# A change to a kernel

A Trainium2 kernel in raw Bass. Each change is traced through the code before it is run; then its result is given, and at the end why.

## The inputs

From the reference program:

~~~python
D_MODEL = 1024
BATCH = 1
SEQ = 512
DEPTH = 4
CHUNK = 64
N_MIXERS = 3
CONV_A_WIDTH = 31
CONV_C_WIDTH = 3
SGU_BLOCK = 128
SGU_HEADS = 8
SGU_WIDTH = 2 * D_MODEL
SGU_GROUP = SGU_WIDTH // SGU_HEADS
D_FF = -(-8 * D_MODEL // (3 * 256)) * 256
D_PLE = 256
ALPHA = (2 * DEPTH) ** 0.25
BETA = (8 * DEPTH) ** -0.25
LN_EPS = 1e-5
N_A = (DEPTH + 2) // 3
N_B = (DEPTH + 1) // 3
N_C = DEPTH // 3
kernel_name = "interleaved_conv_sgu_shortconv_deepnorm_trunk"
_drawn_inputs = setup_inputs
def setup_inputs(seed: int = 0) -> dict:
    key = jax.random.key(seed)
    ks = jax.random.split(key, 32)
    f32 = jnp.float32
    def nrm(k, shape, scale):
        return jax.random.normal(k, shape, f32) * scale
    D, E = D_MODEL, SGU_WIDTH
    return {
        "x": nrm(ks[0], (BATCH, SEQ, D), 1.0),
        "p": nrm(ks[1], (DEPTH, BATCH, SEQ, D_PLE), 1.0),
        "a_w_pw1": nrm(ks[2], (N_A, D, 2 * D), D ** -0.5),
        "a_b_pw1": nrm(ks[3], (N_A, 2 * D), 0.02),
        "a_w_dw": nrm(ks[4], (N_A, CONV_A_WIDTH, D), CONV_A_WIDTH ** -0.5),
        "a_b_dw": nrm(ks[5], (N_A, D), 0.02),
        "a_ln_g": 1.0 + nrm(ks[6], (N_A, D), 0.02),
        "a_ln_b": nrm(ks[7], (N_A, D), 0.02),
        "a_w_pw2": nrm(ks[8], (N_A, D, D), BETA * D ** -0.5),
        "b_w_in": nrm(ks[9], (N_B, D, 2 * E), D ** -0.5),
        "b_b_in": nrm(ks[10], (N_B, 2 * E), 0.02),
        "b_ln_g": 1.0 + nrm(ks[11], (N_B, E), 0.02),
        "b_ln_b": nrm(ks[12], (N_B, E), 0.02),
        "b_w_s": nrm(ks[13], (N_B, SGU_HEADS, SGU_BLOCK, SGU_BLOCK), SGU_BLOCK ** -0.5),
        "b_b_s": 1.0 + nrm(ks[14], (N_B, SGU_HEADS, SGU_BLOCK), 0.02),
        "b_w_out": nrm(ks[15], (N_B, E, D), BETA * E ** -0.5),
        "c_w_in": nrm(ks[16], (N_C, D, 3 * D), D ** -0.5),
        "c_w_conv": nrm(ks[17], (N_C, CONV_C_WIDTH, D), CONV_C_WIDTH ** -0.5),
        "c_w_out": nrm(ks[18], (N_C, D, D), BETA * D ** -0.5),
        "ln1_g": 1.0 + nrm(ks[19], (DEPTH, D), 0.02),
        "ln1_b": nrm(ks[20], (DEPTH, D), 0.02),
        "ln2_g": 1.0 + nrm(ks[21], (DEPTH, D), 0.02),
        "ln2_b": nrm(ks[22], (DEPTH, D), 0.02),
        "ffn_w_gate": nrm(ks[23], (DEPTH, D, D_FF), D ** -0.5),
        "ffn_w_up": nrm(ks[24], (DEPTH, D, D_FF), D ** -0.5),
        "ffn_w_down": nrm(ks[25], (DEPTH, D_FF, D), BETA * D_FF ** -0.5),
        "ple_w_gate": nrm(ks[26], (DEPTH, D, D), D ** -0.5),
        "ple_w_proj": nrm(ks[27], (DEPTH, D_PLE, D), D_PLE ** -0.5),
        "ple_norm_g": 1.0 + nrm(ks[28], (DEPTH, D), 0.02),
    }
def setup_inputs(seed=0):
    import zlib
    import numpy as np
    out = dict(_drawn_inputs(seed))
    spreads = {}
    factors = {'a_b_pw1': 8.0,
     'a_b_dw': 8.0,
     'a_ln_g': 54.896,
     'a_ln_b': 55.532,
     'b_b_in': 8.0,
     'b_ln_g': 64.0,
     'b_ln_b': 64.0,
     'b_b_s': 64.0,
     'ple_norm_g': 3.228,
     'ln1_g': 3.374,
     'ln1_b': 3.429,
     'ln2_g': 3.327,
     'ln2_b': 3.459}
    for name, (base, spread) in spreads.items():
        noise = np.random.default_rng([zlib.crc32(name.encode()), seed]).standard_normal(out[name].shape)
        drawn = base * np.exp(spread * noise) if base else spread * noise
        out[name] = __import__('jax').numpy.asarray(drawn.astype(out[name].dtype))
    for name, factor in factors.items():
        out[name] = (out[name] * factor).astype(out[name].dtype)
    return out
~~~

## The kernel

This version passes the check below. Parts that the changes do not touch are left out, as marked.

~~~python
from contextlib import ExitStack
import concourse.bass as bass
from concourse import mybir
ALU = mybir.AluOpType
ACT = mybir.ActivationFunctionType
F32 = mybir.dt.float32
F32R = mybir.dt.float32r
P = 128
BANK = 512
D_MODEL = 1024
SEQ = 512
DEPTH = 4
CHUNK = 64
X_PIECES = ((0, 1), (1, 1), (2, 2), (4, 2), (6, 2))
TAPS_A = 31
# ... lines 16 to 28 stand in the diff
SGU_HEADS = 8
SGU_WIDTH = 2 * D_MODEL
# ... lines 31 to 34 left out
DT = D_MODEL // P
FT = D_FF // P
# ... lines 37 to 39 left out
UK = 2
RING = 6
TILES = 4
LEAD = 4
HALF = SEQ // 2
SKEW = 4
AHEAD = RING - SKEW
class Group:
    def __init__(self, stage, index, g, unit, units, mark):
        self.stage, self.index, self.g, self.unit, self.units, self.mark = stage, index, g, unit, units, mark
        self.tail_g, self.whole = g, None
# ... lines 51 to 54 left out
    def end(self):
        return self.mark + self.units - 1 + TILES
class Stage:
    def __init__(self, kind, layer, k_tiles):
        self.kind, self.layer, self.k_tiles = kind, layer, k_tiles
        self.groups = []
        self.src0 = self.gate0 = self.prod0 = self.norm = self.apply = self.out0 = None
def plan():
    stages, freed = [], {}
    at = {"unit": 0, "g": 0, "mark": 0, "x": DT, "gate": 0, "prod": 0, "halves": 0, "apply": 0, "whole": 0}
    def stage(kind, layer, k_tiles, n_groups, source=DT, skip=None, first=0):
# ... lines 66 to 105 left out
    def write(s, tiles=DT):
        s.out0 = at["x"]
        at["x"] += tiles
    for layer in range(DEPTH):
# ... lines 110 to 149 left out
ROW_TILES = -(-N_ROWS // P)
N_ROW_DMAS = sum((ROW0[_name] + _n * DT - 1) // P - ROW0[_name] // P + 1 for _name, _n in ROW_LIST)
def trunk(nc, ins, out):
    stages, totals, freed = plan()
# ... lines 154 to 157 left out
    with ctx:
# ... lines 159 to 167 left out
        w_hi, _ = sb("w_hi", RING * UK * BANK, F32R)
        xf, _ = sb("xf", DT * SEQ)
        a_hi, a_at = sb("a_hi", DT * SEQ, F32R)
        a_lo, _ = sb("a_lo", DT * SEQ, F32R)
# ... lines 172 to 174 left out
        h_hi, h_at = sb("h_hi", FT * SEQ, F32R)
        h_lo, _ = sb("h_lo", FT * SEQ, F32R)
        h_f32 = also("h_f32", 2 * FT * SEQ, F32, h_at)
        tmp, _ = sb("tmp", 6 * SEQ)
        mean, mean_at = sb("mean", SEQ)
        var, _ = sb("var", SEQ)
# ... lines 181 to 184 left out
        prm, _ = sb("prm", ROW_TILES * P)
        ident, _ = sb("ident", P)
        ones, _ = sb("ones", P)
        ones_r, _ = sb("ones_r", P, F32R)
        small, _ = sb("small", 128)
        assert base[0] <= nc.sbuf_usable_end, (base[0], nc.sbuf_usable_end)
        psum = ctx.enter_context(nc.psum_tensor("psum", [P, 8 * BANK], F32))
        raw_u = [raw[:, r * UK * BANK:(r + 1) * UK * BANK] for r in range(RING)]
        hi_u = [w_hi[:, r * UK * BANK:(r + 1) * UK * BANK] for r in range(RING)]
        lo_u = [w_lo[:, r * UK * BANK:(r + 1) * UK * BANK] for r in range(RING)]
        def tiles(t, m, n=1, width=SEQ):
            return t[:, m * width:(m + n) * width]
        def tile3(t, m, n, width=SEQ):
            return tiles(t, m, n, width).rearrange("p (n s) -> p n s", n=n)
        def many(ap, n):
            return ap.rearrange("p (o w) -> p o w", o=1).broadcast_to([P, n, ap.shape[1]])
        def bank(g, j, n=1):
            b = (g % 2) * TILES + j
            return psum[:, b * BANK:(b + n) * BANK]
# ... lines 204 to 235 left out
        HL = FT
# ... lines 237 to 239 left out
        CONV_Y = HL + 8
        PROJ, PROJ_SQ = DT, 0
        V_BIAS, ROW_SUM, B_S, W_T, W_S = HL + 10, HL + 14, HL + 16, HL + 18, HL + 20
# ... lines 243 to 249 left out
        SPLIT_HIGH = (CONV_Y + DT) * SEQ
        N_LOW = (HL * SEQ - SPLIT_LOW) // CW
# ... lines 252 to 258 stand in the diff
                return mean_var[:, 0:CW]
            if slot < N_LOW:
                at = SPLIT_LOW + slot * CW
                return h_hi[:, at:at + CW]
            at = SPLIT_HIGH - HL * SEQ + (slot - N_LOW) * CW
            return h_lo[:, at:at + CW]
        def by_phase(ap):
            return ap.rearrange("p (v q) -> p q v", q=2)
        def phased(ap):
# ... lines 268 to 279 stand in the diff
            return t[:, at:at + TILE_ROWS]
# ... lines 281 to 288 stand in the diff
            return tiles(tmp, n % 2), tiles(tmp, 2 + n % 2)
        def prm_taps(s):
            c = ROW0["a_w_dw"] + s.layer // 3 * TAPS_A * DT
            return prm[:, c:c + TAPS_A * DT]
        taps_hi = h_lo[:, TAPS_AT:TAPS_AT + TAPS_A * DT]
        taps_lo = h_f32[:, HL * SEQ + TAPS_AT + TAPS_A * DT:HL * SEQ + TAPS_AT + 2 * TAPS_A * DT]
        def diag(k, part):
            n, per = 2 * k + part, DT * SEQ // P
# ... lines 297 to 303 stand in the diff
            if f < MIX_FIRST:
                return tiles(h_lo, ROW_SUM - HL + f)
            return tiles(h_hi, f - MIX_FIRST) if f < MIX_FIRST + DT else tiles(h_lo, f - MIX_FIRST - DT)
# ... lines 307 to 313 stand in the diff
            return tile3(a_f32, TT * half, TT)[:, :, c:c + n * P]
        def out_bank(m):
            return stages[-1].groups[0 if m < TILES + 2 else 1].g, m % TILES if m < TILES else m % 2
        def out_psum(m0, n, t0=0, n_t=TT):
            g, c = out_bank(m0)
            return bank(g, t0, n_t).rearrange("p (t d) -> p t d", t=n_t)[:, :, c * P:(c + n) * P]
        used = []
# ... lines 321 to 326 stand in the diff
            return next(s for s in stages if s.kind == "ffn_in" and s.layer == layer)
# ... lines 328 to 333 stand in the diff
        x_hi_ready = sem("x_hi_ready")
# ... lines 335 to 365 left out
        diag_ready = sem("diag_ready")
# ... lines 367 to 371 left out
        conv_sums = sem("conv_sums")
# ... lines 373 to 380 stand in the diff
        proj_freed = sem("proj_freed")
# ... lines 382 to 426 left out
            def add(self, ins_):
                ins_.then_inc(self.s, 1)
                self.n += 1
            def settle(self, back=0):
                if self.n > back:
                    self.eng.wait_ge(self.s, self.n - back)
        def w_src(stage):
            L, k = stage.layer, stage.kind
            view = lambda ap: ap.rearrange("(a p) n -> p a n", p=P)
            if k == "conv_in":
                return view(ins["a_w_pw1"][L // 3]), ((0, 256), (D_MODEL, 256))
            if k == "sgu_u":
                return view(ins["b_w_in"][0]), ((0, 512),)
            if k == "sgu_v":
                return view(ins["b_w_in"][0]), ((SGU_WIDTH, 512),)
            if k == "short_in":
                return view(ins["c_w_in"][0]), ((D_MODEL, 256), (2 * D_MODEL, 256))
            if k == "short_gate":
                return view(ins["c_w_in"][0]), ((0, 512),)
            if k == "mixer_out":
                w = (ins["a_w_pw2"][L // 3], ins["b_w_out"][0], ins["c_w_out"][0])[L % 3]
                return view(w), ((0, 512),)
            if k == "ffn_out":
                return view(ins["ffn_w_down"][L]), ((0, 512),)
            if k == "ple_proj":
                return view(ins["ple_w_proj"][L]), ((0, 512),)
# ... lines 453 to 458 stand in the diff
                if u >= RING:
                    sp.wait_ge(*slot_freed(u))
# ... lines 461 to 478 stand in the diff
                sp.dma_start(x_in.rearrange("p (t d) -> p t d", t=TT)[:, :, columns],
                             ins["x"][0].rearrange("(t p) d -> p t d", p=P)[:, :, columns]).then_inc(x_landed[c], 16)
            def turn_phases(s, n):
                made, whole = turned(n)
                sp.wait_ge(phase_out, len(PHASED) * (s.layer // 3) + n + 1)
# ... lines 484 to 491 stand in the diff
                for name, n in ROW_LIST:
                    ap = ins[name]
                    ap = ap.rearrange("a b n -> (a b n)") if len(ap.shape) == 3 else ap.rearrange("a n -> (a n)")
                    rows = ap.rearrange("(r c) -> r c", c=P)
                    r, end = ROW0[name], ROW0[name] + n * DT
                    while r < end:
                        k = min(end, (r // P + 1) * P) - r
                        sp.dma_start(h_f32[r % P:r % P + k, CONV_Y * SEQ + (r // P) * P:CONV_Y * SEQ + (r // P + 1) * P],
                                     rows[r - ROW0[name]:r - ROW0[name] + k, :]).then_inc(row_landed, 16)
# ... lines 501 to 503 left out
            for s in stages:
                for grp in s.groups:
                    for ku in range(grp.units):
# ... lines 507 to 516 left out
                        if u + 1 < len(x_landed):
                            load_x(u + 1)
# ... lines 519 to 525 stand in the diff
                            sp.wait_ge(pe_done, s.groups[0].mark)
                            sp.dma_start(tiles(h_f32, V_BIAS, 4), ins["b_b_in"][0:1, SGU_WIDTH:2 * SGU_WIDTH]
                                         .broadcast_to([P, SGU_WIDTH])).then_inc(sgu_landed, 16)
                            sp.dma_start(tiles(h_f32, B_S, 2), ins["b_b_s"].rearrange("a h t -> a (h t)")
                                         .broadcast_to([P, SGU_HEADS * SGU_BLOCK])).then_inc(sgu_landed, 16)
                            sp.dma_start(tiles(h_f32, W_S, 2).rearrange("p (h s) -> p h s", h=SGU_HEADS),
                                         ins["b_w_s"][0].rearrange("h t s -> t h s")).then_inc(sgu_landed, 16)
            for part, (m0, n) in enumerate(OUT_PARTS):
                sp.wait_ge(*((out_copied, part + 1) if part < 2 else (out_last, 2)))
# ... lines 535 to 538 left out
        def _(pool):
# ... lines 540 to 544 left out
            pool.memset(rep, 0.0).then_inc(const_ready, 1)
            pool.wait_ge(const_ready, 4)
            for r in range(2):
                pool.affine_select(out=rep, in_=rep, compare_op=ALU.not_equal, fill=1.0,
# ... lines 549 to 554 stand in the diff
            def turn_x(m):
                pe.wait_ge(x_landed[next(c for c, (m0, n) in enumerate(X_PIECES) if m0 <= m < m0 + n)], 16)
                if m >= TILES:
                    pe.wait_ge(xf_ready, m - TILES + 1)
                for t in range(TT):
                    last = pe.transpose(bank(1, m % TILES)[:, t * P:(t + 1) * P],
                                        x_in[:, t * D_MODEL + m * P:t * D_MODEL + (m + 1) * P], ident[:, :])
                last.then_inc(x_t_done, 1)
# ... lines 563 to 581 left out
            def unit_by_k(s, grp, ku, waits, last=None, between=None):
                slot, by_token = (grp.unit + ku) % RING, s.kind == "sgu_v"
                first = grp.unit == 0
# ... lines 585 to 628 left out
            def source(s, k):
# ... lines 630 to 634 left out
                if s.kind == "mixer_out" and s.layer % 3 == 1:
                    _, t, m = u_tile(k)
# ... lines 637 to 650 left out
            def phase_tap(s, n, e):
                at = e % 2 * (CW // 2) + e // 2
                for w, x in ((0, 1), (1, 0), (0, 0)):
# ... lines 654 to 660 stand in the diff
                x_hi, x_lo = (conv_split(len(PHASED), part)[:, h * HALF + k:h * HALF + k + HALF] for part in range(2))
                pe.matmul(o, diag(k, 0), x_lo, start=(k == 0), stop=False)
# ... lines 663 to 683 stand in the diff
                        if n == len(PHASED) - 1 and e == CENTRE_AT:
                            take_half(s.taps_g + 1)
                            centre(s)
                    last.then_inc(taps_done, 1)
                pe.wait_ge(conv_lo_ready, len(SPLIT_TILES) * (c + 1))
                pe.wait_ge(phase_out, len(PHASED) * c + len(PHASED) - 1)
                for h in range(2):
                    o = hcol(taps_bank(s, h), h)
                    for part, (k0, k1) in enumerate(LAST_PARTS):
                        if h == 0:
                            pe.wait_ge(diag_ready, n_diags * c + n_diag + part + 1)
                        for k in range(k0, k1):
                            last = last_tap(k, o, h)
# ... lines 697 to 705 left out
            def stats_half(s, h):
# ... lines 707 to 714 left out
                last = pe.matmul(sum_z, ones[:, :], hcol(tiles(tmp, 5), h), start=True, stop=(h == 0))
                if h == 1:
                    pe.wait_ge(z_added, s.norm + 1)
                    for j in range(2):
                        last = pe.matmul(sum_z, ones[:, :], hcol(tiles(pair_sums, j), h), start=False, stop=(j == 1))
# ... lines 720 to 730 left out
            def starts(grp, k, j, h):
                first = k == (UK * (grp.units - SKEW) if grp.whole is not None else 0)
# ... lines 733 to 862 left out
            def turn_mix(s):
                take_half(s.table_g)
                pe.wait_ge(sgu_landed, 48)
                for h in range(SGU_HEADS):
                    last = pe.transpose(bank(s.table_g, 0, 2)[:, h * P:(h + 1) * P],
                                        tiles(h_f32, W_S, 2)[:, h * P:(h + 1) * P], ident[:, :])
                last.then_inc(ws_t_done, 1)
            def mix_rows(s):
                pe.wait_ge(ws_t_ready, 1)
                for i in range(2):
                    last = pe.matmul(bank(s.table_g, 2 + i), ones[:, :], tiles(h_f32, W_T + i), start=True, stop=True)
                last.then_inc(rowsum_done, 1)
            def mix(s, q):
# ... lines 876 to 878 left out
                for f in range(TILES * q, TILES * (q + 1)):
                    head = f * P // (SGU_WIDTH // SGU_HEADS)
                    for t in range(TT):
                        last = pe.matmul(bank(g, f % TILES)[:, t * P:(t + 1) * P], v[:, t, f * P:(f + 1) * P],
# ... lines 883 to 929 left out
        def _(act):
            own = Steps(act, act_step)
            def load_first(a, landed):
                view, columns = w_src(stages[0])
                dst = raw_u[0].rearrange("p (a n) -> p a n", a=UK)
                for i, (c, _) in enumerate(columns):
                    act.dma_start(dst[:, a, 256 * i:256 * (i + 1)], view[:, a, c:c + 256]).then_inc(landed, 16)
            load_first(0, first_landed)
# ... lines 938 to 945 stand in the diff
                    split(u)
                split_end[0] = max(end, split_end[0])
            act.copy(ones_r[:, :], ones[:, :]).then_inc(prm_ready, 1)
            act.wait_ge(first_landed, 32)
            act.copy(hi_u[0][:, 0:BANK], raw_u[0][:, 0:BANK]).then_inc(first_hi, 1)
            for m in range(DT):
                if m == 1:
                    act.wait_ge(raw_landed[0], 32)
                    act.copy(hi_u[0][:, BANK:2 * BANK], raw_u[0][:, BANK:2 * BANK]).then_inc(hi_ready, 1)
# ... lines 955 to 961 left out
            act.copy(prm[:, 0:N_ROWS], psum[:, TILES * BANK:TILES * BANK + N_ROWS]).then_inc(prm_ready, 1)
# ... lines 963 to 968 left out
                own.add(act.activation(small[:, 120:121], ones[:, 0:1], ACT.Sqrt))
# ... lines 970 to 979 stand in the diff
                i = u - s.groups[2].unit
                if i == 0:
# ... lines 982 to 987 left out
            def more_blocks(s, n, k0, k1):
                for k in range(k0, k1):
                    block_tap(s, n, k)
            def last_diags(s, part):
                c, m = s.layer // 3, DT - 1
                for k in range(*LAST_PARTS[part]):
                    act.activation(diag(k, 0), ident[:, :], ACT.Copy, scale=col("a_w_dw", c * TAPS_A + k, m))
                    ins_ = act.activation(diag(k, 1), ident[:, :], ACT.Copy, scale=taps_lo[:, k * DT + m:k * DT + m + 1])
                ins_.then_inc(diag_ready, 1)
            def conv_hi(s, i):
                x = conv_x[:, SPLIT_TILES[i], :]
                if i < len(PHASED):
                    act.copy(phased(conv_split(i, 0)), by_phase(x)).then_inc(conv_hi_ready, 1)
                else:
                    act.copy(conv_split(i, 0), x).then_inc(conv_hi_ready, 1)
            def phase_evict(s, n):
                act.wait_ge(taps_done, (len(PHASED) + 2) * (s.layer // 3) + n + 1)
# ... lines 1005 to 1011 stand in the diff
            def conv_begin(s, m, k):
                c = s.layer // 3
                act.activation(tiles(h_f32, CONV_Y + m), conv_x[:, m, k:k + SEQ], ACT.Identity,
                               bias=col("a_b_dw", c, m), scale=col("a_w_dw", c * TAPS_A + k, m)).then_inc(conv_begun, 1)
            def save_centre(s):
                act.wait_ge(centre_done, s.layer // 3 + 1)
                act.activation(mean[:, :], bank(s.taps_g + 1, 0), ACT.Copy, scale=2.0).then_inc(centre_saved, 1)
# ... lines 1019 to 1117 left out
            def epilogue(s, grp):
# ... lines 1119 to 1121 left out
                if s.kind == "conv_in":
                    for i in range(2):
                        act.wait_ge(pe_done, grp.tile(2 + i))
# ... lines 1125 to 1127 left out
                    if grp.index == 0:
                        act.copy(taps_hi, prm_taps(s)).then_inc(taps_hi_ready, 1)
                    if grp.index == 3:
                        act.wait_ge(pe_done, s.groups[-1].end())
# ... lines 1132 to 1159 stand in the diff
                if s.kind == "short_in":
                    act.wait_ge(pe_done, grp.tile(1))
                    act.copy(tiles(tmp, 2 * (g % 2), 2), bank(g, 0, 2)).then_inc(gate_ready, 1)
                if s.kind == "short_gate":
                    act.wait_ge(prod_ready, s.prod0 + grp.index + 1)
                    for m in range(TILES * grp.index, TILES * (grp.index + 1)):
                        act.copy(tiles(a_hi, m), tiles(h_f32, CONV_Y + m)).then_inc(x_hi_ready, 1)
# ... lines 1167 to 1207 left out
            def mixer_out(s):
                first, last = s.groups
# ... lines 1210 to 1249 left out
            for s in stages:
# ... lines 1251 to 1259 left out
                for grp in s.groups:
                    if s.kind == "conv_in" and grp.index > 0:
                        for u in range(split_end[0], grp.unit + grp.units + LEAD):
# ... lines 1263 to 1269 stand in the diff
                    split_to(grp.unit + grp.units + LEAD)
                    epilogue(s, grp)
            act.wait_ge(out_t_done, 2)
            act.copy(out_sb(*OUT_PARTS[1]), out_psum(*OUT_PARTS[1])).then_inc(out_copied, 1)
            act.wait_ge(out_t_done, 3)
            act.copy(out_sb(*OUT_PARTS[2])[:, 0:2], out_psum(*OUT_PARTS[2], 0, 2)).then_inc(out_last, 1)
        @block.vector
        def _(dve):
# ... lines 1278 to 1282 left out
            def weight_lo(u):
                dve.wait_ge(hi_ready, u + 1)
                dve.tensor_tensor(lo_u[u % RING], raw_u[u % RING], hi_u[u % RING].bitcast(F32), ALU.subtract)\
# ... lines 1286 to 1292 stand in the diff
            def first_weight_lo(a, ready, done):
                dve.wait_ge(ready, 1)
                part = slice(a * BANK, (a + 1) * BANK)
                dve.tensor_tensor(lo_u[0][:, part], raw_u[0][:, part], hi_u[0][:, part].bitcast(F32), ALU.subtract)\
# ... lines 1297 to 1312 left out
            def three(ap, n):
                return ap.rearrange("p (n s) -> p n s", n=n)
# ... lines 1315 to 1318 left out
                dve.tensor_tensor(ysum[:, :], tiles(tmp, 4), tiles(tmp, 5), ALU.add).then_inc(ysum_ready, 1)
            def conv_evict(s, h):
# ... lines 1321 to 1340 stand in the diff
            def conv_sums_of(s):
                c = s.layer // 3
                y = lambda m, n: tiles(h_f32, CONV_Y + m, n)
                sum_z, sum_sq, both = tiles(tmp, 5), tiles(tmp, 4), tiles(tmp, 4, 2)
                dve.wait_ge(centre_saved, c + 1)
                dve.tensor_tensor(three(y(0, 4), 4), three(y(0, 4), 4), many(mean[:, :], 4), ALU.subtract).then_inc(z_ready, 1)
                own.settle()
                dve.wait_ge(phase_placed, 2 * (c + 1))
                own.add(dve.tensor_tensor(three(y(4, 2), 2), three(y(4, 2), 2), many(mean[:, :], 2), ALU.subtract))
                own.add(dve.tensor_tensor(y(7, 1), y(7, 1), mean[:, :], ALU.subtract))
                dve.wait_ge(z_ready, 6 * c + 1)
# ... lines 1352 to 1358 stand in the diff
                own.add(dve.tensor_tensor(tiles(h_f32, 0, 2), tiles(h_f32, 0, 2), tiles(h_f32, 2, 2), ALU.add))
                dve.wait_ge(z_ready, 6 * c + 4)
                own.settle(back=1)
# ... lines 1362 to 1399 left out
            def conv_lo(s, i):
                dve.wait_ge(conv_hi_ready, len(SPLIT_TILES) * (s.layer // 3) + i + 1)
                lo, x, hi = conv_split(i, 1), conv_x[:, SPLIT_TILES[i], :], conv_split(i, 0).bitcast(F32)
                if i < len(PHASED):
                    lo, x, hi = phased(lo), by_phase(x), phased(hi)
                dve.tensor_tensor(lo, x, hi, ALU.subtract).then_inc(conv_lo_ready, 1)
# ... lines 1406 to 1482 left out
                dve.scalar_tensor_tensor(hcol(var, h), hcol(half_bank(s, h, 1), h if s.kind == "conv_in" else 0), EPS, hcol(var, h),
                                         ALU.add, ALU.subtract).then_inc(half_var, 1)
# ... lines 1485 to 1618 left out
            def convolve(s, m0, w_name, w0, first, end, taps, bias, fresh=True, lo_end_at=0):
                begun = s.kind == "conv_in" and m0 > 0 and fresh
                if begun:
                    dve.wait_ge(conv_begun, 3 * (s.layer // 3) + 2)
                for k in range(first, end):
                    if k > first and (k - first) % 3 == 0:
                        lo_to(min(lo_end[0] + 1, lo_end_at))
                    for m in (m0, m0 + 1) if k > first or not begun else ():
                        x = conv_x[:, m, PAD - taps + 1 + k:PAD - taps + 1 + k + SEQ]
                        y = tiles(h_f32, CONV_Y + m)
                        w = col(w_name, w0 + k, m)
                        own.settle(back=1)
                        if k == first and fresh and bias is not None:
                            own.add(dve.tensor_scalar(y, x, w, col(bias, s.layer // 3, m), ALU.mult, ALU.add))
                        elif k == first and fresh:
                            own.add(dve.tensor_scalar(y, x, w, None, ALU.mult))
                        else:
                            own.add(dve.scalar_tensor_tensor(y, x, w, y, ALU.mult, ALU.add))
            def tap_alone(s, m, k, y, fresh=False):
                x, w = conv_x[:, m, k:k + SEQ], col("a_w_dw", s.layer // 3 * TAPS_A + k, m)
                if fresh:
# ... lines 1640 to 1652 stand in the diff
                for i in range(2):
                    m = 2 * grp.index + i
                    ins_ = dve.scalar_tensor_tensor(conv_x[:, m, PAD:PAD + SEQ], bank(grp.g, i),
                                                    col("a_b_pw1", 2 * (s.layer // 3), m), tiles(gate, i),
                                                    ALU.add, ALU.mult)
# ... lines 1658 to 1676 left out
            def epilogue(s, grp):
# ... lines 1678 to 1692 left out
                if s.kind == "conv_in":
                    y = lambda m, n: tiles(h_f32, CONV_Y + m, n)
                    w = ("a_w_dw", s.layer // 3 * TAPS_A)
                    if grp.index == 0:
# ... lines 1697 to 1700 left out
                        ahead = s.groups[3].unit + s.groups[3].units + LEAD
# ... lines 1702 to 1704 left out
                    if grp.index == 2:
                        gated_input(s, s.groups[2])
                        ahead = s.groups[3].unit + s.groups[3].units + LEAD
# ... lines 1708 to 1710 left out
                        conv_lo(s, 1)
                        lo_more()
                        convolve(s, 0, *w, 24, TAPS_A, TAPS_A, "a_b_dw", fresh=False, lo_end_at=ahead)
                        own.settle()
# ... lines 1715 to 1729 stand in the diff
                        for k in range(TAPS_PE + 1, TAPS_A):
                            own.settle()
                            tap_alone(s, DT - 1, k, tiles(h_f32, CONV_Y + DT - 1))
                        conv_sums_of(s)
                        conv_norm(s)
                if s.kind == "short_gate":
                    own.settle()
                    y4 = tiles(h_f32, CONV_Y + TILES * grp.index, 4)
                    dve.wait_ge(pe_done, grp.end())
# ... lines 1739 to 1855 left out
    arrays, ins = {}, {}
# ... lines 1857 to 1859 left out
        ins[name] = nc.dram_tensor(f"in_{name}_dram", a.shape, mybir.dt.from_np(a.dtype), kind="ExternalInput").ap()
# ... lines 1861 to 1864 left out
~~~

## The check

Each version is built for the chip and then run in the instruction-level simulator with its race detector on. The run must end, and the outputs must be finite and agree with the reference within bounds. A version can fail by a data race, a semaphore race, a deadlock, NaN or inf, wrong values, a read of memory that it has not written, or a refusal by the build. The simulator fills memory that was never written with NaN and refuses most reads of bytes that still belong to an earlier tile. The race detector takes semaphore waits and drains, with what follows from them, as order. Queue order serves between TensorE's matmuls and transposes, except in the row-tile case below; on another engine it does not order a compute instruction's write after an earlier compute instruction's read, whatever the distance. It also counts as data races, when nothing orders them, two engines on one PSUM bank and 32-partition quadrant, reads included; two matmuls from different row tiles of one tiling mode into one bank and quadrant; and two Pool instructions in which different Q7 cores both read or both write the same 16 partitions, the cores being counted from each operand's start partition. A wait on an engine's compute instruction covers its earlier compute instructions. Most reads of SBUF or PSUM bytes last written under another tensor's name are refused, padding included.

## Change 1, to the kernel above

~~~diff
--- before.py
+++ after.py
@@ -16,13 +16,11 @@
 TAPS_C = 3
 TAPS_PE = 27
 LAST_PARTS = ((0, 9), (9, 14), (14, 18), (18, 22), (22, 25), (25, TAPS_PE))
-DIAGS_TO_CENTRE = 4
-DIAGS_TO_EVICT = 5
+PARTS_TO_EVICT = 4
 TAPS_LAST = 9
 CENTRE_AT = 24
-K_SHARED = 6
-SHARED = 2
-PHASED = ((4, 0), (5, 0), (3, K_SHARED), (6, 0))
+PHASED = (4, 5, 6)
+ADD_LAG = 2
 TILE_ROWS = P // 2
 DIAGS_A_UNIT = 6
 SGU_BLOCK = 128
@@ -252,7 +250,7 @@
         N_SPLIT = 2 * len(PHASED) + 1
         TAPS_AT = SPLIT_HIGH + (N_SPLIT - N_LOW) * CW - HL * SEQ
         assert TAPS_AT + 2 * TAPS_A * DT <= HL * SEQ and 2 * TAPS_PE <= 2 * DT * SEQ // P and CW <= 2 * SEQ
-        SPLIT_TILES = [m for m, _ in PHASED] + [DT - 1]
+        SPLIT_TILES = [*PHASED, DT - 1]
         def conv_split(i, part):
             slot = 2 * i + part - 1
             if slot < 0:
@@ -268,12 +266,9 @@
             return ap.rearrange("p (q v) -> p q v", q=2)
         rep = prm[:, ROW_TILES * P - TILE_ROWS:ROW_TILES * P]
         assert N_ROWS + TILE_ROWS <= ROW_TILES * P
-        SHARED_AT = (TAPS_A + 1) * TILE_ROWS
         def block_at(n, k, part):
             if n < 2:
                 return a_blocks, ((2 * n + part) * (TAPS_A + 1) + TAPS_A - k) * TILE_ROWS
-            if n == SHARED:
-                return (h_hi, h_lo)[part], SHARED_AT + (k - K_SHARED) * TILE_ROWS
             return (h_hi, h_lo)[part], (TAPS_A - k) * TILE_ROWS
         def tap_block(n, k, part):
             t, at = block_at(n, k, part)
@@ -281,8 +276,7 @@
         def block_pair(n, e, part, r):
             t, at = block_at(n, e, part)
             return t[r * TILE_ROWS:(r + 1) * TILE_ROWS, at:at + P]
-        def phase_part(n):
-            return (PHASED[n][1] + TAPS_A) // 2
+        PHASE_PART = TAPS_A // 2
         def phase_bank(s, n, r):
             return bank(s.taps_g, 2 * (n % 2) + r)
         def turned(n):
@@ -297,7 +291,7 @@
             t = (a_hi, a_lo)[n // per]
             return t[:, n % per * P:(n % per + 1) * P]
         def taps_bank(s, h):
-            return bank(s.taps_g, 0) if h == 0 else bank(s.taps_g + 1, 1)
+            return bank(s.taps_g, 2) if h == 0 else bank(s.taps_g + 1, 1)
         MIX_FIRST = TILES
         MIX_SPLITS = (2 * TILES - 1, 3 * TILES - 1)
         def uf_hi(f):
@@ -307,7 +301,9 @@
         def following(s):
             return stages[stages.index(s) + 1]
         def lo_of_unit(u):
-            return lo_ready, u + 1
+            if u in summed:
+                return lo_landed[u % RING], sum_landings(u)
+            return lo_ready, lo_counts[u]
         OUT_PARTS = ((0, 4), (4, 2), (6, 2))
         def out_sb(m0, n):
             half, c = m0 // TILES, m0 % TILES * P
@@ -321,6 +317,14 @@
         for s in stages:
             for grp in s.groups:
                 used += [grp.used(ku) for ku in range(grp.units)]
+        summed_runs = [[u for grp in s.groups + following(s).groups for u in range(grp.unit, grp.unit + grp.units) if u >= RING]
+                       for s in stages if s.kind == "conv_in"]
+        summed = set().union(*summed_runs)
+        lo_counts = [sum(v not in summed for v in range(u + 1)) for u in range(totals["unit"])]
+        def raw_landings(u):
+            return 32 * sum(v not in summed for v in range(u % RING, u + 1, RING))
+        def sum_landings(u):
+            return 16 * sum(n_parts(v) for v in range(u % RING, u + 1, RING) if v in summed)
         def slot_freed(u):
             return pe_done, used[u - RING]
         def ffn_in(layer):
@@ -328,6 +332,8 @@
         def sem(name):
             return ctx.enter_context(nc.semaphore(name))
         raw_landed = [sem(f"raw_landed{r}") for r in range(RING)]
+        hi_landed = [sem(f"hi_landed{r}") for r in range(RING)]
+        lo_landed = [sem(f"lo_landed{r}") for r in range(RING)]
         hi_ready = sem("hi_ready")
         lo_ready = sem("lo_ready")
         pe_done = sem("pe_done")
@@ -373,8 +379,6 @@
         enter_done = sem("enter_done")
         taps_done = sem("taps_done")
         phase_out = sem("phase_out")
-        no_blocks = sem("no_blocks")
-        shared_blocks = sem("shared_blocks")
         phase_turned = [sem(f"phase_turned{n}") for n in range(len(PHASED))]
         phase_placed = sem("phase_placed")
         proj_sq = sem("proj_sq")
@@ -453,6 +457,24 @@
             if k == "ple_gate":
                 return view(ins["ple_w_gate"][L]), ((0, 512),)
             assert False, k
+        def parts_of(s, grp, k0):
+            rows, whole = slice(k0, k0 + UK), slice(None)
+            if s.kind == "ffn_in":
+                both = [ins[name][s.layer].rearrange("(a p) n -> p a n", p=P) for name in ("ffn_w_gate", "ffn_w_up")]
+                return [((whole, whole, slice(256 * i, 256 * (i + 1))),
+                         view[:, rows, 256 * grp.index:256 * (grp.index + 1)]) for i, view in enumerate(both)]
+            view, columns = w_src(s)
+            starts = [c + step * grp.index for c, step in columns]
+            if len(starts) == 2:
+                return [((whole, whole, slice(256 * i, 256 * (i + 1))), view[:, rows, c:c + 256])
+                        for i, c in enumerate(starts)]
+            if grp.unit + k0 // UK in summed:
+                return [((whole, whole), view[:, rows, starts[0]:starts[0] + BANK])]
+            return [((whole, i), view[:, k0 + i, starts[0]:starts[0] + BANK]) for i in range(UK)]
+        def unit_place(u):
+            return next((s, grp, u - grp.unit) for s in stages for grp in s.groups if grp.unit <= u < grp.unit + grp.units)
+        def n_parts(u):
+            return len(w_src(unit_place(u)[0])[1])
         @block.sync
         def _(sp):
             def load(u, parts):
@@ -461,18 +483,6 @@
                 dst = raw_u[u % RING].rearrange("p (a n) -> p a n", a=UK)
                 for to, view in parts:
                     sp.dma_start(dst[to], view).then_inc(raw_landed[u % RING], 16)
-            def parts_of(s, grp, k0):
-                rows, whole = slice(k0, k0 + UK), slice(None)
-                if s.kind == "ffn_in":
-                    both = [ins[name][s.layer].rearrange("(a p) n -> p a n", p=P) for name in ("ffn_w_gate", "ffn_w_up")]
-                    return [((whole, whole, slice(256 * i, 256 * (i + 1))),
-                             view[:, rows, 256 * grp.index:256 * (grp.index + 1)]) for i, view in enumerate(both)]
-                view, columns = w_src(s)
-                starts = [c + step * grp.index for c, step in columns]
-                if len(starts) == 2:
-                    return [((whole, whole, slice(256 * i, 256 * (i + 1))), view[:, rows, c:c + 256])
-                            for i, c in enumerate(starts)]
-                return [((whole, i), view[:, k0 + i, starts[0]:starts[0] + BANK]) for i in range(UK)]
             def load_x(c):
                 m, n = X_PIECES[c]
                 columns = slice(m * P, (m + n) * P)
@@ -484,8 +494,7 @@
                 for q in range(2):
                     for r in range(2):
                         sp.dma_start(whole[r * TILE_ROWS:(r + 1) * TILE_ROWS, q * HALF:(q + 1) * HALF],
-                                     made[(q ^ (n == SHARED)) * TILE_ROWS:((q ^ (n == SHARED)) + 1) * TILE_ROWS,
-                                          r * HALF:(r + 1) * HALF])\
+                                     made[q * TILE_ROWS:(q + 1) * TILE_ROWS, r * HALF:(r + 1) * HALF])\
                           .then_inc(phase_turned[n], 16)
             def load_rows():
                 n_dma = 0
@@ -519,7 +528,8 @@
                         if s.kind == "mixer_out" and s.layer % 3 == 0 and grp.index == 1 and ku == AHEAD:
                             for n in range(len(PHASED)):
                                 turn_phases(s, n)
-                        load(u, parts_of(s, grp, ku * UK))
+                        if u not in summed:
+                            load(u, parts_of(s, grp, ku * UK))
                         if grp.unit + ku == RING - 1:
                             load_rows()
                         if s.kind == "ple_gate" and s.layer == 0 and grp.index == 1 and ku == 1:
@@ -549,6 +559,30 @@
                                    base=-r * TILE_ROWS, pattern=[[-1, TILE_ROWS]], channel_multiplier=1)\
                     .then_inc(const_ready, 1)
                 pool.wait_ge(const_ready, 5 + r)
+            def load_hi(u):
+                s, grp, ku = unit_place(u)
+                pool.wait_ge(*slot_freed(u))
+                dst = hi_u[u % RING].rearrange("p (a n) -> p a n", a=UK)
+                for to, view in parts_of(s, grp, ku * UK):
+                    pool.dma_start(dst[to], view).then_inc(hi_landed[u % RING], 16)
+            def add_raw(u):
+                s, grp, ku = unit_place(u)
+                pool.wait_ge(hi_ready, u + 1)
+                dst = lo_u[u % RING].rearrange("p (a n) -> p a n", a=UK)
+                for to, view in parts_of(s, grp, ku * UK):
+                    pool.dma_start(dst[to], view, accum_op=ALU.add).then_inc(lo_landed[u % RING], 16)
+            for run in summed_runs:
+                added = run[0]
+                for u in run:
+                    s, grp, ku = unit_place(u)
+                    held = s.kind == "mixer_out" and grp.index == 1 and ku == AHEAD
+                    while added < (u if held else u - ADD_LAG + 1):
+                        add_raw(added)
+                        added += 1
+                    load_hi(u)
+                while added <= run[-1]:
+                    add_raw(added)
+                    added += 1
         @block.tensor
         def _(pe):
             pe.wait_ge(const_ready, 3)
@@ -654,7 +688,7 @@
                     for r in range(2):
                         moving = conv_split(n, x)[r * TILE_ROWS:(r + 1) * TILE_ROWS, at:at + HALF]
                         last = pe.matmul(phase_bank(s, n, r)[:, 0:HALF], block_pair(n, e, w, r), moving,
-                                         start=(e == PHASED[n][1] and (w, x) == (0, 1)),
+                                         start=(e == 0 and (w, x) == (0, 1)),
                                          stop=(e == TAPS_A and (w, x) == (0, 0)))
                 return last
             def last_tap(k, o, h):
@@ -663,21 +697,17 @@
                 pe.matmul(o, diag(k, 1), x_hi, start=False, stop=False)
                 return pe.matmul(o, diag(k, 0), x_hi, start=False, stop=(k == TAPS_PE - 1))
             def conv_taps(s):
-                c, n_diags, n_diag = s.layer // 3, 2 * (len(PHASED) - 1) + len(LAST_PARTS), 0
+                c, n_diags, n_diag = s.layer // 3, 2 * len(PHASED) + len(LAST_PARTS), 0
                 pe.wait_ge(pe_done, s.groups[-1].end())
                 take_half(s.taps_g)
-                for n, (m, k0) in enumerate(PHASED):
+                for n in range(len(PHASED)):
                     pe.wait_ge(conv_lo_ready, len(SPLIT_TILES) * c + n + 1)
                     if n >= 2:
                         pe.wait_ge(phase_out, len(PHASED) * c + n - 1)
-                    if n == SHARED:
-                        pe.wait_ge(no_blocks, c + 1)
-                        pe.wait_ge(shared_blocks, 2 * (c + 1))
-                    else:
-                        n_diag += 1
-                        pe.wait_ge(diag_ready, n_diags * c + n_diag)
-                    for e in range(k0, TAPS_A + 1):
-                        if n != SHARED and e == phase_part(n):
+                    n_diag += 1
+                    pe.wait_ge(diag_ready, n_diags * c + n_diag)
+                    for e in range(TAPS_A + 1):
+                        if e == PHASE_PART:
                             n_diag += 1
                             pe.wait_ge(diag_ready, n_diags * c + n_diag)
                         last = phase_tap(s, n, e)
@@ -938,8 +968,13 @@
             load_first(1, raw_landed[0])
             act.wait_ge(const_ready, 3)
             def split(u):
-                act.wait_ge(raw_landed[u % RING], 32 * (u // RING + 1))
-                act.copy(hi_u[u % RING], raw_u[u % RING]).then_inc(hi_ready, 1)
+                r = u % RING
+                if u in summed:
+                    act.wait_ge(hi_landed[r], sum_landings(u))
+                    act.activation(lo_u[r], hi_u[r].bitcast(F32), ACT.Copy, scale=-1.0).then_inc(hi_ready, 1)
+                    return
+                act.wait_ge(raw_landed[r], raw_landings(u))
+                act.copy(hi_u[r], raw_u[r]).then_inc(hi_ready, 1)
             split_end = [0]
             def split_to(end):
                 for u in range(split_end[0], min(end, totals["unit"])):
@@ -970,10 +1005,10 @@
             def no_block(t, at):
                 return act.activation(t[:, at:at + TILE_ROWS], rep, ACT.Copy, scale=0.0)
             def block_tap(s, n, k):
-                c, (m, k0) = s.layer // 3, PHASED[n]
+                c, m = s.layer // 3, PHASED[n]
                 act.activation(tap_block(n, k, 0), rep, ACT.Copy, scale=col("a_w_dw", c * TAPS_A + k, m))
                 ins_ = act.activation(tap_block(n, k, 1), rep, ACT.Copy, scale=taps_lo[:, k * DT + m:k * DT + m + 1])
-                if k + 1 in (phase_part(n), TAPS_A):
+                if k + 1 in (PHASE_PART, TAPS_A):
                     ins_.then_inc(diag_ready, 1)
             def split_with_diags(s, u):
                 split_to(u + 1)
@@ -1005,7 +1040,7 @@
                 both = bank(s.taps_g, 2 * (n % 2), 2).rearrange("p (r v) -> p r v", r=2)[:, :, 0:HALF]
                 act.copy(turned(n)[0].rearrange("p (r v) -> p r v", r=2), both).then_inc(phase_out, 1)
             def phase_place(s, n):
-                m = PHASED[n][0]
+                m = PHASED[n]
                 act.wait_ge(phase_turned[n], 64 * (s.layer // 3 + 1))
                 act.activation(by_phase(tiles(h_f32, CONV_Y + m)), phased(turned(n)[1]), ACT.Identity,
                                bias=col("a_b_dw", s.layer // 3, m)).then_inc(phase_placed, 1)
@@ -1132,28 +1167,24 @@
                         for t in (h_hi, h_lo):
                             for z in range(2):
                                 no_block(t, z * (TAPS_A + 1) * TILE_ROWS)
-                            last = no_block(t, SHARED_AT + (TAPS_A - K_SHARED + 1) * TILE_ROWS)
-                        last.then_inc(no_blocks, 1)
-                        more_blocks(s, 3, 0, phase_part(3))
+                        more_blocks(s, 2, 0, PHASE_PART)
                         act.wait_ge(prod_ready, s.prod0 + 4)
+                        conv_hi(s, 2)
                         conv_hi(s, 3)
-                        conv_hi(s, 4)
                         conv_begin(s, DT - 1, TAPS_PE)
                         split_more(AHEAD)
                         phase_evict(s, 0)
-                        more_blocks(s, 3, phase_part(3), TAPS_A)
-                        phase_evict(s, 1)
+                        more_blocks(s, 2, PHASE_PART, TAPS_A)
                         phase_place(s, 0)
                         last_diags(s, 0)
+                        phase_evict(s, 1)
+                        last_diags(s, 1)
                         phase_place(s, 1)
+                        save_centre(s)
+                        for part in range(2, PARTS_TO_EVICT):
+                            last_diags(s, part)
                         phase_evict(s, 2)
-                        for part in range(1, DIAGS_TO_CENTRE):
-                            last_diags(s, part)
-                        save_centre(s)
-                        for part in range(DIAGS_TO_CENTRE, DIAGS_TO_EVICT):
-                            last_diags(s, part)
-                        phase_evict(s, 3)
-                        for part in range(DIAGS_TO_EVICT, len(LAST_PARTS)):
+                        for part in range(PARTS_TO_EVICT, len(LAST_PARTS)):
                             last_diags(s, part)
                         conv_squares(s)
                         conv_norm(s)
@@ -1263,7 +1294,7 @@
                             split_with_diags(s, u)
                             if u == s.groups[3].unit + s.groups[3].units + 1:
                                 act.wait_ge(prod_ready, s.prod0 + 3)
-                                for i in range(3):
+                                for i in range(2):
                                     conv_hi(s, i)
                                 conv_begin(s, 2, 0)
                                 conv_begin(s, 3, 0)
@@ -1286,7 +1317,8 @@
                    .then_inc(lo_ready, 1)
             def lo_to(end):
                 for u in range(lo_end[0], min(end, totals["unit"])):
-                    weight_lo(u)
+                    if u not in summed:
+                        weight_lo(u)
                 lo_end[0] = max(end, lo_end[0])
             def lo_more(n=1):
                 lo_to(lo_end[0] + n)
@@ -1321,20 +1353,8 @@
                 z, o = tiles(h_f32, CONV_Y + DT - 1), taps_bank(s, h)
                 dve.wait_ge(taps_done, (len(PHASED) + 2) * (s.layer // 3) + len(PHASED) + 1 + h)
                 dve.tensor_tensor(hcol(z, h), hcol(o, h), hcol(z, h), ALU.add).then_inc(z_ready, 1)
-            def phase_add(s, n):
-                dve.wait_ge(phase_turned[n], 64 * (s.layer // 3 + 1))
-                own.settle()
-                y = by_phase(tiles(h_f32, CONV_Y + PHASED[n][0]))
-                own.add(dve.tensor_tensor(y, y, phased(turned(n)[1]), ALU.add))
-            def make_shared_blocks(s, part):
-                dve.wait_ge(pe_done, s.groups[-1].end())
-                m, n = PHASED[SHARED][0], TAPS_A - K_SHARED
-                taps = (taps_lo if part else prm_taps(s)).rearrange("p (k m) -> p k m", m=DT)[:, K_SHARED:TAPS_A, m:m + 1]
-                to = (h_hi, h_lo)[part][:, SHARED_AT + TILE_ROWS:SHARED_AT + (n + 1) * TILE_ROWS]
-                dve.tensor_tensor(three(to, n), many(rep, n), taps.broadcast_to([P, n, TILE_ROWS]), ALU.mult)\
-                   .then_inc(shared_blocks, 1)
             def place_centred(s, n):
-                m = PHASED[n][0]
+                m = PHASED[n]
                 dve.wait_ge(phase_turned[n], 64 * (s.layer // 3 + 1))
                 dve.scalar_tensor_tensor(by_phase(tiles(h_f32, CONV_Y + m)), phased(turned(n)[1]), col("a_b_dw", s.layer // 3, m),
                                          by_phase(mean[:, :]), ALU.add, ALU.subtract).then_inc(z_ready, 3)
@@ -1352,7 +1372,7 @@
                 own.add(dve.tensor_tensor(both, y(0, 2), y(2, 2), ALU.add))
                 own.settle()
                 own.add(dve.tensor_tensor(both, both, y(4, 2), ALU.add))
-                place_centred(s, 3)
+                place_centred(s, 2)
                 own.settle()
                 own.add(dve.tensor_tensor(sum_z, sum_sq, sum_z, ALU.add))
                 dve.wait_ge(sq_ready, 4 * c + 1)
@@ -1640,13 +1660,6 @@
                     own.add(dve.tensor_scalar(y, x, w, None, ALU.mult))
                 else:
                     own.add(dve.scalar_tensor_tensor(y, x, w, y, ALU.mult, ALU.add))
-            def convolve_alone(s, m, first, end):
-                sums = tiles(h_f32, CONV_Y + m), tiles(tmp, 5)
-                for k in range(first, end):
-                    own.settle(back=1)
-                    tap_alone(s, m, k, sums[(k - first) % 2], fresh=(k == first + 1))
-                own.settle()
-                own.add(dve.tensor_tensor(sums[0], sums[0], sums[1], ALU.add))
             def gated_input(s, grp):
                 gate = tiles(tmp, 2 * (grp.g % 2), 2)
                 dve.wait_ge(gate_ready, s.gate0 + grp.index + 1)
@@ -1715,15 +1728,10 @@
                         convolve(s, 2, *w, 0, 4, TAPS_A, "a_b_dw", lo_end_at=ahead)
                         gated_input(s, s.groups[3])
                         conv_lo(s, 2)
-                        for part in range(2):
-                            make_shared_blocks(s, part)
-                        convolve(s, 2, *w, 4, K_SHARED, TAPS_A, "a_b_dw", fresh=False, lo_end_at=ahead)
                         conv_lo(s, 3)
-                        conv_lo(s, 4)
+                        convolve(s, 2, *w, 4, TAPS_A, TAPS_A, "a_b_dw", fresh=False, lo_end_at=ahead)
                         lo_to(ahead)
                         lo_more(AHEAD)
-                        convolve_alone(s, 2, K_SHARED, TAPS_A)
-                        phase_add(s, 2)
                         norm_centre_sum(y)
                     if grp.index == 3:
                         dve.wait_ge(conv_begun, 3 * (s.layer // 3 + 1))
~~~

### Trace

1. The diff in order.
 - Constants: `PHASED = (4, 5, 6)` replaces four pairs. `PARTS_TO_EVICT = 4` and `ADD_LAG = 2` are new; the shared-block constants go.
 - `SPLIT_TILES`, `block_at`, `PHASE_PART`: slots in a_blocks, h_hi, h_lo. `taps_bank` for h=0 moves from bank 0 to bank 2 of `taps_g`.
 - `lo_of_unit`, `summed`, `lo_counts`, `raw_landings`, `sum_landings`, and semaphores `hi_landed`, `lo_landed` (6 each). `no_blocks` and `shared_blocks` go.
 - `parts_of` moves out of the SP block; `unit_place` and `n_parts` are new. SP skips summed units, and the q swap in the turning DMAs goes.
 - Pool gains `load_hi` into `hi_u` and `add_raw` into `lo_u`.
 - PE: `start` at e == 0, waits in `conv_taps`.
 - ACT: `split` writes -hi into `lo_u`; the group-3 order changes; `conv_hi` runs twice early.
 - DVE: `weight_lo` is skipped for summed units; `phase_add`, `make_shared_blocks` and `convolve_alone` go; tiles 2 and 3 are convolved whole.

2. Which units are summed? `conv_in` has 4 groups of 4 units (UK=2, DT=8) and `mixer_out` 2 groups of 4. In layer 0 the run is 6..23, with 16..23 the mixer. Layer 3 has a full run of 24.

3. Counts. For u=6: `sum_landings` is 16*2 = 32, and `parts_of` issues two DMAs for conv_in, 32. For u=18 (slot 0), 6 and 12 give 64 and the mixer unit gives 16, total 80; `parts_of` returns one whole DMA since 18 is in `summed`. They agree. `raw_landings(24)` counts 0 and 24, so 64; unit 0 posts 32 on `raw_landed[0]` from `load_first(1, ...)`. `lo_counts[5]` = 6 and `lo_counts[24]` = 7, matching the skipped `weight_lo`.

4. Is the slot reuse ordered? `load_hi(u)` waits `slot_freed(u)`, so PE has finished u-6. ACT waits `hi_landed`, then `act.activation(lo_u[r], hi_u[r].bitcast(F32), ACT.Copy, scale=-1.0).then_inc(hi_ready, 1)`. `add_raw` waits `hi_ready, u + 1` before accumulating. PE takes lo from `lo_landed`. Each access of a slot is chained by a semaphore, and the accumulate's read of its destination comes after ACT's write. The next increments of `hi_landed[r]` and `lo_landed[r]` come only after PE used u, hence after both waiters. No two units are in flight on one semaphore.

5. Are the DMAs legal? `hi_u` is F32R and the source F32. The Trainium skill's DMA page gives casts, a float32r destination among them, and accumulation to GpSimd only; both issue from Pool. Destinations are disjoint: column halves, or the whole unit. Values: lo = -hi + raw, the same difference that `ALU.subtract` gave. The dtype line of `w_lo` is left out.

6. Can Pool hang? At u=8 it has issued adds through 6, then waits for PE to use unit 2, whose lo is in `lo_ready`. At u=17 it adds through 15 (hi split in ACT's group-2 loop, which ends at 12+4), then waits used[11]. At u=22 (mixer group 1, ku=2) `held` adds through 21; units 20 and 21 are split by `split_more(AHEAD)` before any phase eviction. At u=23 adds reach 21, then used[17] is awaited. Would PE need lo of 22 before finishing 17? The mixer order is in lines left out; likely unit 17's second pass needs nothing past unit 21, which is already added. After the loop 22 and 23 are added. SP no longer blocks on these loads, so it reaches `turn_phases`.

7. Phase blocks for n=2. The two `no_block` writes sit at 0 and 32*64 = 2048 of h_hi and h_lo; e=0 reads 1984..2112 and e=31 reads 0..128, both fully covered. The removed `no_blocks` wait: the zero blocks are earlier ACT instructions than the `diag_ready` of `more_blocks(s, 2, 0, PHASE_PART)`, and a wait covers earlier ones. PHASE_PART = 15: the first increment at k=14 covers e<15, the second at k=30 covers the rest. `n_diags` is 6+6 = 12: six block marks, six last parts.

8. PSUM banks. n=0 takes 0,1; n=1 takes 2,3; n=2 takes 0,1 after `phase_out` >= 3c+1. The last tap h=0 writes bank 2 after `phase_out` >= 3c+2, that is after n=1 was evicted. n=2 is still evicted from 0,1 meanwhile, so no sharing. h=1 uses bank 1 of the other half.

9. ACT now issues `last_diags(s, 0)` before `phase_evict(s, 1)`: does it overwrite blocks that PE still reads? k=0..8 gives n=0..17, a_hi columns 0..2303. Blocks of n=1 start at 2*32*64 = 4096, the length of a_hi. Blocks of n=0 are finished by `phase_evict(s, 0)`. The line that places a_blocks is left out; from the start of a_hi there is no overlap. Part 2 reaches n=32, into a_lo, but follows `phase_evict(s, 1)`.

10. tmp reuse: `phase_evict(2)` writes tmp 0, whose earlier DMA read is covered by `phase_place(0)`'s wait for 64 on `phase_turned[0]`. tmp 2 is read by `phase_place(0)` before `phase_out` lets SP write it again. Tile 6 is finished by `place_centred(s, 2)`, after all four DMAs.

11. Split tiles. `SPLIT_TILES` is 4,5,6,7. The early two belong to group 2, covered by `prod_ready` +3; tiles 6 and 7 follow +4. `conv_lo(s, 2)` now stands after `gated_input(s, s.groups[3])`, so ACT and DVE cannot hold each other. Slots reach 2*3+1-1 = 6, and N_SPLIT is 7. `mean` aliases the hi split of tile 4; `save_centre` waits for the centre, issued in phase n=2, after n=0. TAPS_AT falls by two CW together with the slots; N_LOW's inputs are left out, but the old assert needs N_LOW of at least 5, and 5 to 7 keeps the taps above the conv output.

12. Tiles 2 and 3: taps 0..3 then 4..30 with `fresh=False`, each once. Tiles 4 and 5 still give `phase_placed` two per layer, and z_ready's +3 is kept. `turn_phases` without the swap is the form that the other phases used.

13. Weighing. No printed line leaves an access unordered or a count wrong. The riskiest new access is the accumulate into `lo_u`, closed by `pool.wait_ge(hi_ready, u + 1)` before and `lo_landed` after. The remaining doubt lies in the mixer order and buffer placements that are left out. The forecast is a pass.

Verdict before the run: it passes the check (chance of passing: 75 in 100).

### Result

The version passed the check. It also gave the right result on a Trainium2 chip.

## Why change 1 passed

A near version failed with a data race:

~~~text
RaceCondition: Single-core race (core 0)
READ(w_hi_51) without proper synchronization with prior op WRITE(w_hi_51) that updates hi_landed4 to 48, but this READ only waited on hi_landed4 >= 32. The prior op is SDMA packets on SWDGE queue 0 (qPoolDynamic) engines 0,1,2,3,4,5,6,7,8,9,10,11,12,13,14,15 (#36 on engine 0).
Prior Instruction I-1384 :  PL DMACopy wait:S[pe_done]>=17 out=[dt.float32r@w_hi_51_set+4096:[[6144, 128], [512, 2], [1, 512]]] in=[dt.float32@in_a_w_pw2_dram_set:[[1024, 128], [131072, 2], [1, 512]]] queue=qPoolDynamic mode=Copy oob_is_err=True cce_op=AluOpType.bypass single_packet=False ant_dge_precooked=False  update:S[hi_landed4]+=16
[cut]
~~~

From that version to this one (the hunks that bear on the fault; one other is left out):

~~~diff
--- before.py
+++ after.py
@@ -303,5 +303,5 @@
         def lo_of_unit(u):
             if u in summed:
-                return lo_landed[u % RING], 16 * n_parts(u) * landings[u]
+                return lo_landed[u % RING], sum_landings(u)
             return lo_ready, lo_counts[u]
         OUT_PARTS = ((0, 4), (4, 2), (6, 2))
@@ -321,9 +321,9 @@
                        for s in stages if s.kind == "conv_in"]
         summed = set().union(*summed_runs)
-        landings, lo_counts = [], []
-        for u in range(totals["unit"]):
-            before = [v for v in range(u % RING, u + 1, RING) if (v in summed) == (u in summed)]
-            landings.append(len(before))
-            lo_counts.append((lo_counts[-1] if u else 0) + (u not in summed))
+        lo_counts = [sum(v not in summed for v in range(u + 1)) for u in range(totals["unit"])]
+        def raw_landings(u):
+            return 32 * sum(v not in summed for v in range(u % RING, u + 1, RING))
+        def sum_landings(u):
+            return 16 * sum(n_parts(v) for v in range(u % RING, u + 1, RING) if v in summed)
         def slot_freed(u):
             return pe_done, used[u - RING]
@@ -965,8 +971,8 @@
                 r = u % RING
                 if u in summed:
-                    act.wait_ge(hi_landed[r], 16 * n_parts(u) * landings[u])
+                    act.wait_ge(hi_landed[r], sum_landings(u))
                     act.activation(lo_u[r], hi_u[r].bitcast(F32), ACT.Copy, scale=-1.0).then_inc(hi_ready, 1)
                     return
-                act.wait_ge(raw_landed[r], 32 * landings[u])
+                act.wait_ge(raw_landed[r], raw_landings(u))
                 act.copy(hi_u[r], raw_u[r]).then_inc(hi_ready, 1)
             split_end = [0]
~~~

The easiest place to break is a summed slot whose units post different amounts. Slot 4 holds units 10, 16 and 22. Unit 10 is `conv_in` and posts two DMAs, 32; units 16 and 22 are `mixer_out` and post one each, 16. So `hi_landed[4]` goes 32, 48, 64.

`sum_landings` adds `16 * n_parts(v)` for the unit itself and each earlier summed unit of the slot, so `split(16)` waits for 48. `lo_of_unit` uses the same sum for `lo_landed`.

The near version waited for `16 * n_parts(u) * landings[u]`, which for unit 16 is 16 * 1 * 2 = 32. Unit 10 had already brought the semaphore there. Its message says this exactly: the DMA from `in_a_w_pw2_dram_set` into `w_hi_51_set+4096` (4 * 1024, slot 4) updates `hi_landed4` to 48, while the read waited only for 32. The reader is likely ACT's negating copy into `lo_u`.

The rule is in the message and follows from the DMA page: the data is known to have landed only after the full increment.

The other protected place is the Pool order. The `held` case issues the adds of units 20 and 21 before `load_hi(22)` waits for unit 16 to be used. The near version's Pool loop is not printed, so the run shown does not bear on this order.

The trace in hindsight. Step 3 decided it: it ran the counts across the change from two DMAs to one, giving 32, 64, then 80 for unit 18, which the code confirms. Step 4 rightly added that slot reuse keeps two units from sharing a semaphore in flight, and step 6 traced the `held` adds correctly. 

Step 6 left the mixer order, step 9 the placement of `a_blocks`, step 11 the inputs of `N_LOW` and step 5 the dtype of `w_lo` to lines that are left out. The simulator run settles these for the checker, and the separate chip run gave the right result.

To carry over. When loads that post different numbers of DMA increments share one semaphore per ring slot, check that each wait is the running sum of what every load of that slot, up to and including the awaited one, posts, not the current load's amount times the number of loads.
